# A change to a kernel

A Trainium2 kernel in raw Bass. Each change is traced through the code before it is run; then its result is given, and at the end why.

## The inputs

From the reference program:

~~~python
D_MODEL = 1024
BATCH = 1
SEQ = 1024
DEPTH = 1
GRID_W = 64
D_MIX = D_MODEL
GDN_WIDTH = D_MIX // 2
NA_WIDTH = D_MIX - GDN_WIDTH
GDN_HEAD_DIM = 128
GDN_HEADS = GDN_WIDTH // GDN_HEAD_DIM
NA_HEAD_DIM = 64
NA_HEADS = NA_WIDTH // NA_HEAD_DIM
CONV_WIDTH = 5
GDN_CHUNK = 64
GDN_CONV_CH = 3 * GDN_WIDTH
NA_WIN_R = 8
NA_WIN_C = 16
NA_QBLK_C = 16
NA_KSPAN_C = NA_QBLK_C + NA_WIN_C
D_FF = 4 * D_MODEL
DEEPNORM_ALPHA = (2 * DEPTH) ** 0.25
DEEPNORM_BETA = (8 * DEPTH) ** -0.25
LN_EPS = 1e-5
RMS_EPS = 1e-6
SPLIT_POINTS = (3 * GDN_WIDTH, 4 * GDN_WIDTH, 4 * GDN_WIDTH + 2 * GDN_HEADS, 4 * GDN_WIDTH + 4 * GDN_HEADS)
D_IN = 4 * GDN_WIDTH + 4 * GDN_HEADS + 3 * NA_WIDTH
_first_inputs = first_inputs
_narrow_inputs = first_inputs
HEAD_DIM = 64
N_HEADS = 8
N_KV_HEADS = 2
GQA_GROUP = N_HEADS // N_KV_HEADS
ATTN_WIDTH = N_HEADS * HEAD_DIM
KV_WIDTH = N_KV_HEADS * HEAD_DIM
CONV_WIDTH_2 = D_MODEL - ATTN_WIDTH
MIX_WIDTH = ATTN_WIDTH + CONV_WIDTH_2
WINDOW = 128
def setup_inputs(seed=0):
    out = dict(first_inputs(seed))
    for name, value in second_inputs(seed + 1).items():
        if name != "x":
            out[name + "_2"] = value
    for name, value in third_inputs(seed + 2).items():
        if name != "x":
            out[name + "_3"] = value
    return out
def setup_inputs(seed=0):
    import zlib
    import numpy as np
    out = dict(_drawn_inputs(seed))
    spreads = {}
    factors = {'meta_tokens_3': 5.038,
     'norm_mix_w_3': 3.19,
     'b_gate_3': 5.749,
     'gla_norm_w_3': 17.429,
     'norm_mlp_w_3': 8.0}
    for name, (base, spread) in spreads.items():
        noise = np.random.default_rng([zlib.crc32(name.encode()), seed]).standard_normal(out[name].shape)
        drawn = base * np.exp(spread * noise) if base else spread * noise
        out[name] = jnp.asarray(drawn.astype(out[name].dtype))
    for name, factor in factors.items():
        out[name] = (out[name] * factor).astype(out[name].dtype)
    return out
~~~

## The kernel

This version passes the check below. Parts that the changes do not touch are left out, as marked.

~~~python
from contextlib import ExitStack
import numpy as np
import concourse.bass as bass
from concourse import mybir
F32 = mybir.dt.float32
F32R = mybir.dt.float32r
I32 = mybir.dt.int32
ALU = mybir.AluOpType
ACT = mybir.ActivationFunctionType
AX = mybir.AxisListType
P = 128
D = 1024
DC = D // P
T = 1024
HALF = 512
TC = T // P
# ... lines 17 to 22 left out
ALPHA = 2.0 ** 0.25
# ... lines 24 to 27 left out
GH = 4
NH1 = 8
GRID = 64
# ... lines 31 to 56 left out
GDN_LEVELS = 7
# ... lines 58 to 65 left out
    for name, (first, width) in CONSTS.items():
# ... lines 67 to 78 left out
def lay_gdn_levels():
    s = np.arange(P)
    out = np.zeros((P, 2, P), np.float32)
    for d in range(2):
        for l in range(GDN_LEVELS):
            b, n = 1 << l, GRID >> l
            first = P - (P >> l)
# ... lines 86 to 92 left out
def build_program(nc, g):
    ctx = ExitStack()
    with ctx:
# ... lines 96 to 106 left out
        def sem(name):
            return ctx.enter_context(nc.semaphore(name))
# ... lines 109 to 137 left out
        ps = ctx.enter_context(nc.psum_tensor("ps", [P, 8, HALF], F32))
# ... lines 139 to 389 left out
        def ln_dve(dve, m):
# ... lines 391 to 395 left out
            for i in range(2):
                part = m.x[:, 4 * i:4 * i + 4, :]
# ... lines 398 to 406 left out
            def low(c):
# ... lines 408 to 411 left out
                ins = nc.vector.tensor_scalar(x, x, ALPHA, resb[:, m.res, c:c + 1], ALU.mult, ALU.add)
# ... lines 413 to 451 left out
        def rms_dve(dve, m):
# ... lines 453 to 459 left out
            def low(c):
                m.wait(dve, "hi", c + 1)
                nc.vector.tensor_tensor(a[:, m.half, 1, c, META:W], m.q[:, c % 6, :], a[:, m.half, 0, c, META:W].bitcast(F32),
                                        ALU.subtract).then_inc(m.s["split"], 1)
# ... lines 464 to 490 left out
        def last_act(act, m):
# ... lines 492 to 500 left out
            nc.scalar.activation(rs, ps[:, m.bank, :], ACT.Ln, bias=param(m.eps), scale=1.0 / D).then_inc(m.s["rs"], 1)
# ... lines 502 to 531 left out
        NL = GDN_LEVELS
        BAND = KR * GRID
# ... lines 534 to 553 left out
        n_bias = xs2.take("n_bias", [P, NP, 2 * KR - 1, GRID])
        n_mask = xs2.take("n_mask", [P, GRID])
        G_LOG, G_CUM, G_TOT, G_BETA, G_NEGDEC, G_KDEC, G_LAST, G_TMP = range(8)
        G_CUMB, G_NCUM = G_TOT, G_TMP
        def gate(i):
            return g_gates[:, i].rearrange("p d c h -> p (d c h)")
        x_res = [sem(f"x_res{h}") for h in range(2)]
        g_names = ["tap", "silu", "sq", "sum", "ln", "rs", "norm", "tr", "vt"]
        gp = {name: sem(f"gp_{name}") for name in g_names}
        g_pads, gg_in, gg_tr, gg, gg_act, gg_sum = (sem(name) for name in ["g_pads", "gg_in", "gg_tr", "gg", "gg_act", "gg_sum"])
        stored, nb_in, nb_rows, nb_done = sem("stored"), sem("nb_in"), sem("nb_rows"), sem("nb_done")
        nv_pe, nv_act, nv_dve = sem("nv_pe"), sem("nv_act"), sem("nv_dve")
        def ab1_act(act, u):
            nc.scalar.activation(g_ab[:, :], ps[0:16, u.bank:u.bank + 2, :].rearrange("p b n -> p (b n)"), ACT.Copy)\
                .then_inc(bank_free(u), 1)
        def cv1_act(act, u):
# ... lines 570 to 575 left out
            nc.scalar.activation(g_raw[:, 2:T + 2], banks(u.bank), ACT.Copy).then_inc(bank_free(u), 1)
        def store1_act(act, u):
            if u.nth:
                act.wait_ge(stored, 16 * u.nth)
            func = ACT.Silu if u.kind == "z1" else ACT.Copy
            nc.scalar.activation(staged[:, :], banks(u.bank), func).then_inc(bank_free(u), 1)
        def nk1_act(act, u):
# ... lines 583 to 585 left out
            nc.scalar.activation(n_k[:, u.j, :], banks(u.bank), ACT.Copy).then_inc(bank_free(u), 1)
# ... lines 587 to 602 left out
        def nv1_act(act):
            for b in range(0, TC, 2):
                act.wait_ge(nv_pe, b + 1)
                nc.scalar.activation(n_v[:, b, :], ps[:, b, :], ACT.Copy).then_inc(nv_act, 1)
# ... lines 607 to 614 left out
        def conv1_dve(dve, i):
# ... lines 616 to 618 left out
            if h >= 2:
                dve.wait_ge(gp["norm"], 2 * (h - 1))
                dve.wait_ge(gp["tr"], h - 1)
            for tap in range(NT):
                w = param("conv_w", NT * i + tap)
                if tap == 0:
                    ins = nc.vector.tensor_scalar(out[:, :], g_raw[:, 0:T], w, None, ALU.mult)
                else:
                    dve.wait_ge(gp["tap"], NT * i + tap)
                    ins = nc.vector.scalar_tensor_tensor(out[:, :], g_raw[:, tap:tap + T], w, out[:, :], op0=ALU.mult, op1=ALU.add)
                ins.then_inc(gp["tap"], 1)
# ... lines 630 to 654 left out
        def heads_act(act):
            for step in range(3 * GH + 3):
# ... lines 657 to 666 left out
                if t == 1:
                    rstd1_act(act, h, 0)
                    square1_act(act, h, 1)
                    act.wait_ge(gp["tr"], h + 1)
                    nc.scalar.activation(g_vt[:, :, h, :], banks(6).rearrange("p (c t) -> p c t", t=P), ACT.Copy).then_inc(gp["vt"], 1)
# ... lines 672 to 674 left out
        def heads_pe(pe):
            for step in range(3 * GH + 3):
# ... lines 677 to 685 left out
                if step >= 3 and t == 1:
# ... lines 687 to 693 left out
                    last.then_inc(gp["tr"], 1)
# ... lines 695 to 711 left out
        def gates_dve(dve):
            steps = [0]
            def step(ins):
                steps[0] += 1
                ins.then_inc(gg, 1)
# ... lines 717 to 740 left out
            step(nc.vector.tensor_tensor(gate(G_KDEC), gate(G_TOT), gate(G_CUM), ALU.subtract))
            yield
            dve.wait_ge(gg_act, 8)
            step(nc.vector.tensor_tensor(gate(G_CUMB), gate(G_CUM), gate(G_TMP), ALU.subtract))
# ... lines 745 to 771 left out
        g_gu, g_A, g_D, g_Dt, g_R = (both(name, [P, GH, P]) for name in ["g_gu", "g_A", "g_D", "g_Dt", "g_R"])
        n_of = work.take("n_of", [P, 5, NP, P])
        g_S, g_qd, g_kd, g_vn, g_dec = (both(name, [P, GH, P]) for name in ["g_S", "g_qd", "g_kd", "g_vn", "g_dec"])
        g_qk = both("g_qk", [P, 2, GH, P])
        slots_at = [x_at + 4 * DC * T + 8 * UNIT * z for z in range(SLOTS)]
        n_v = Region(slots_at[1], slots_at[3]).take("n_v", [P, TC, NP * P])
        n_ptr = Region(slots_at[0], slots_at[1])
        n_pt = [n_ptr.take(f"n_pt{c}", [P, KR // 2, P]) for c in range(NP)]
        n_zsq = Region(slots_at[0], slots_at[1]).take("n_zsq", [P, NP, GRID])
        n_last = Region(slots_at[3], slots_at[3] + 8 * UNIT)
        n_vx = [n_last.take(f"n_vx{j}", [P, NP * P]) for j in range(2)]
        n_z = n_last.take("n_z", [P, NP, P])
        n_small = n_last.take("n_small", [P, 8, NP])
        N_MAX, N_MAX2, N_NEG, N_SUM, N_INV, N_INV2, N_SS, N_R = range(8)
        gs_names = ["gu", "t1", "t0", "A", "qk", "qd", "R", "oe", "dec", "dm", "eg", "vn", "ident", "kd", "vb", "row", "kk", "kq", "kS", "V",
                    "o", "AT", "kt", "S", "su", "lev", "Dt", "D", "tr", "Q", "X"]
        gs = {name: sem(f"gs_{name}") for name in gs_names}
        na_names = ["s", "m", "neg", "p", "pt", "ptc", "inv", "av", "sq", "ss", "r", "z", "f", "of"]
        na = {name: sem(f"na_{name}") for name in na_names}
        n_zero = sem("n_zero")
        zq_in = [sem(f"zq_in{j}") for j in range(2)]
        vx_in = [sem(f"vx_in{j}") for j in range(2)]
        n_copied = sem("n_copied")
        z_in = sem("z_in")
        go = {name: sem(f"go_{name}") for name in ["sq", "sum", "ln", "rs", "norm", "end"]}
        def chunk_of(n, d):
            return n if d == 0 else TC - 1 - n
        def toks(c):
            return slice(P * c, P * c + P)
        def once(n, d):
            return 2 * n + d + 1
        def both_ways(n):
# ... lines 804 to 813 stand in the diff
            return 2 * (NL - 1) * n + 2 * (l - 1) + d + 1
        def four(t):
            return t.rearrange("p h x -> p (h x)")
        def gbank(d, i):
            return 3 * d + i
        def pbank(b):
            return ps[:, b, :].rearrange("p (h x) -> p h x", h=GH)
        def gmask(d, j):
            return g_mask[:, d, j, :].unsqueeze(1).to_broadcast([P, GH, P])
        def gcols(i, n, d):
            c = chunk_of(n, d)
            return g_gates[:, i, d, c, :].unsqueeze(2).to_broadcast([P, GH, P])
        def gcol(i, n, d, h):
# ... lines 827 to 832 stand in the diff
            return g_lev[:, d, first:first + n].unsqueeze(1).unsqueeze(3).to_broadcast([P, GH, n, 1 << l])
        STEPS = range(-1, TC)
        EARLY = 10
        def gdn_slots():
            return [(n, s) for n in STEPS for s in range(EARLY if n < 0 else 0, 14)] + [(TC, 0)]
        GDN_STEPS = len(gdn_slots())
        def gdn_pe(pe):
            def heads(b, lhsT, rhs, start=True, stop=True):
                for h in range(GH):
                    last = nc.tensor.matmul(pbank(b)[:, h, :], lhsT[:, h, :], rhs[:, h, :], start=start, stop=stop)
# ... lines 843 to 851 stand in the diff
                return last
            def step_out(m, d):
                pe.wait_ge(gs["vn"], last_once(m, d))
                pe.wait_ge(gs["qd"], once(m, d))
                for h in range(GH):
                    o = pbank(gbank(d, 1))[:, h, :]
                    nc.tensor.matmul(o, g_S[d][:, h, :], g_qd[d][:, h, :], start=True, stop=False)
                    last = nc.tensor.matmul(o, g_vn[d][:, h, :], g_qk[d][:, m % 2, h, :], start=False, stop=True)
                last.then_inc(gs["o"], 1)
            def step_turned(n, d):
                pe.wait_ge(gs["A"], once(n, d))
                turned(gbank(d, 2), g_A[d]).then_inc(gs["AT"], 1)
            pe.wait_ge(nv_act, 4)
            pe.wait_ge(nv_dve, 4)
            for n, s in gdn_slots():
# ... lines 867 to 870 left out
                if s == 0 and 0 < n < TC:
                    step_out(m, 0)
                    step_turned(n, 0)
                    step_turned(n, 1)
                    step_out(m, 1)
                    for d in range(2):
                        pe.wait_ge(gs["eg"], once(n, d))
                        pe.wait_ge(gs["t0"], once(n, d))
                        pe.wait_ge(gs["kd"], once(m, d))
                        heads(gbank(d, 0), g_kd[d], g_vn[d]).then_inc(gs["su"], 1)
                if s == 0 and n == TC:
                    step_out(m, 1)
                    step_out(m, 0)
# ... lines 884 to 909 stand in the diff
                        c = toks(chunk_of(n, d))
# ... lines 911 to 920 stand in the diff
                    for d in both_ways(n):
                        pe.wait_ge(gs["R"], once(n, d))
                        pe.wait_ge(gs["Dt"], level(n, d, NL - 1))
                        heads(gbank(d, 1), g_Dt[d], g_R[d]).then_inc(gs["V"], 1)
                if s == 13 and n + 1 < TC:
                    for d in range(2):
                        k = g_kT[:, :, toks(chunk_of(n + 1, d))]
                        heads(gbank(d, 2), k, k).then_inc(gs["kk"], 1)
                yield
        def gdn_act(act):
            for n, s in gdn_slots():
                m, l = n - 1, (s + 1) // 2
                if s == 0 and n < TC:
                    for d in range(2):
                        if n:
                            act.wait_ge(gs["V"], once(m, d))
                        nc.scalar.activation(g_Dt[d][:, :, :], const("ident").unsqueeze(1).to_broadcast([P, GH, P]), ACT.Copy)\
                            .then_inc(gs["ident"], 1)
                    for d in range(2):
                        act.wait_ge(gs["t0"], once(n, d))
                        for h in range(GH):
# ... lines 942 to 951 stand in the diff
                        for h in range(GH):
                            ins = nc.scalar.activation(g_R[d][:, h, :], g_vt[:, chunk_of(n, d), h, :], ACT.Copy, scale=gcol(G_BETA, n, d, h))
                        ins.then_inc(gs["vb"], 1)
                if s == 10 and n >= 0:
                    for d in range(2):
                        act.wait_ge(gs["kt"], once(n, d))
                        for h in range(GH):
                            ins = nc.scalar.activation(g_kd[d][:, h, :], pbank(gbank(d, 0))[:, h, :], ACT.Copy, scale=gcol(G_KDEC, n, d, h))
                        ins.then_inc(gs["kd"], 1)
                if s == 12 and n + 1 < TC:
                    for d in range(2):
                        act.wait_ge(gs["t1"], once(n + 1, d))
                        for h in range(GH):
                            t = g_dec[d][:, h, :]
                            ins = nc.scalar.activation(t, t, ACT.Exp, bias=gcol(G_CUMB, n + 1, d, h))
                        ins.then_inc(gs["dec"], 1)
                if s == 13:
                    for d in both_ways(n):
                        if n >= 0:
                            act.wait_ge(gs["V"], last_once(n, d))
                            nc.scalar.activation(four(g_vn[d][:, :, :]), ps[:, gbank(d, 1), :], ACT.Copy).then_inc(gs["vn"], 1)
                        if n + 1 < TC:
                            act.wait_ge(gs["t0"], once(n + 1, d))
                            nc.scalar.activation(four(g_R[d][:, :, :]), ps[:, gbank(d, 0), :], ACT.Exp).then_inc(gs["eg"], 1)
# ... lines 976 to 982 left out
        def gdn_dve(dve):
            unit_done(dve, nv1s[-1])
            for d in range(2):
                nc.vector.memset(g_S[d][:, :, :], 0.0).then_inc(gs["S"], 1)
            for n, s in gdn_slots():
                m, l = n - 1, (s + 1) // 2
                if s == 0 and n < TC:
                    for d in range(2):
                        dve.wait_ge(gs["AT"], once(n, d))
                        nc.vector.tensor_tensor(halves(g_gu[d][:, :, :], 0, 1 - d), halves(pbank(gbank(d, 2)), 0, 1 - d), lev_mask(0, d), ALU.mult)\
                            .then_inc(gs["lev"], 1)
                    for d in range(2):
                        dve.wait_ge(gs["ident"], once(n, d))
                        dve.wait_ge(gs["lev"], level(n, d, 0))
                        part = halves(g_Dt[d][:, :, :], 0, 1 - d)
                        nc.vector.tensor_tensor(part, part, halves(g_gu[d][:, :, :], 0, 1 - d), ALU.subtract).then_inc(gs["Dt"], 1)
                if s == 0 and n:
                    for d in both_ways(m):
                        dve.wait_ge(gs["o"], last_once(m, d))
                        out = g_o[:, :, toks(chunk_of(m, d))]
                        if m < TC // 2:
                            nc.vector.tensor_copy(out, pbank(gbank(d, 1))).then_inc(gs["oe"], 1)
                        else:
                            dve.wait_ge(gs["oe"], TC)
                            nc.vector.tensor_tensor(out, out, pbank(gbank(d, 1)), ALU.add).then_inc(gs["oe"], 1)
                if s == 0 and 0 < n < TC:
                    for d in range(2):
                        dve.wait_ge(gs["su"], once(m, d))
                        dve.wait_ge(gs["S"], once(m, d))
                        for h in range(GH):
                            ins = nc.vector.scalar_tensor_tensor(g_S[d][:, h, :], g_S[d][:, h, :], gcol(G_LAST, m, d, h),
                                                                 pbank(gbank(d, 0))[:, h, :], op0=ALU.mult, op1=ALU.add)
# ... lines 1015 to 1031 stand in the diff
                        nc.vector.tensor_tensor(g_qd[d][:, :, :], g_R[d][:, :, :], g_qT[:, :, toks(chunk_of(n, d))], ALU.mult)\
                            .then_inc(gs["qd"], 1)
                if s == 6 and n >= 0:
                    for d in range(2):
                        dve.wait_ge(gs["kS"], once(n, d))
                        dve.wait_ge(gs["vb"], once(n, d))
                        for h in range(GH):
                            ins = nc.vector.scalar_tensor_tensor(g_R[d][:, h, :], pbank(gbank(d, 0))[:, h, :], gcol(G_NEGDEC, n, d, h),
                                                                 g_R[d][:, h, :], op0=ALU.mult, op1=ALU.add)
                        ins.then_inc(gs["R"], 1)
                if s == 8 and n >= 0:
                    for d in range(2):
                        dve.wait_ge(gs["kq"], once(n, d))
                        dve.wait_ge(gs["dm"], once(n, d))
                        q = g_qk[d][:, n % 2]
                        nc.vector.tensor_tensor(q, pbank(gbank(d, 1)), q, ALU.mult).then_inc(gs["qk"], 1)
# ... lines 1048 to 1050 left out
                if s == 12 and n + 1 < TC:
                    for d in range(2):
                        dve.wait_ge(gs["row"], once(n + 1, d))
                        if n >= 0:
                            dve.wait_ge(gs["A"], once(n, d))
                        nc.vector.tensor_tensor(g_dec[d][:, :, :], gmask(d, 2), pbank(gbank(d, 0)), ALU.subtract).then_inc(gs["t1"], 1)
                    for d in range(2):
                        nc.vector.tensor_tensor(g_qk[d][:, (n + 1) % 2], pbank(gbank(d, 0)), gmask(d, 1), ALU.add).then_inc(gs["t0"], 1)
                if s == 13 and n + 1 < TC:
                    for d in range(2):
                        dve.wait_ge(gs["kk"], once(n + 1, d))
                        dve.wait_ge(gs["dec"], once(n + 1, d))
                        nc.vector.tensor_tensor(g_A[d][:, :, :], pbank(gbank(d, 2)), g_dec[d][:, :, :], ALU.mult).then_inc(gs["A"], 1)
# ... lines 1064 to 1068 left out
        RO = [2 * c + i for c in CHUNKS for i in range(2)]
# ... lines 1070 to 1079 left out
        def spans(k):
# ... lines 1081 to 1084 left out
            return [(GRID, BAND, r0, dr0), (0, GRID, r0 + KR - 1, dr0 + KR - 1)]
        def diagonals(t, width):
            return [(slice(GRID * j, GRID * j + GRID), t[GRID * j:GRID * j + GRID, :, width * j:width * (j + 1)]) for j in range(2)]
        def na_pe(pe):
            def score(k, c):
# ... lines 1090 to 1095 left out
                for t0, t1, row, _ in spans(k):
                    last = nc.tensor.matmul(ps[:, 6, t0:t1], n_zq[k % 2][:, c, :], n_k[:, c, row * GRID:row * GRID + t1 - t0], start=True, stop=True)
# ... lines 1098 to 1120 left out
            for i in range(GDN_STEPS):
                for k, p in na_rows(i):
# ... lines 1123 to 1138 left out
                    if p == 11:
                        pe.wait_ge(na["z"], k + 1)
                        for c in range(NP):
                            last = nc.tensor.matmul(ps[:, 7, c * GRID:(c + 1) * GRID], n_z[:, c, :], const("fold"), start=True, stop=True)
                        last.then_inc(na["f"], 1)
                yield
        def na_act(act):
            def chance(k, c):
                s = n_s[:, c, :]
                nc.scalar.activation(s, s, ACT.Exp, bias=n_small[:, N_NEG, c:c + 1], scale=float(GRID) ** -0.5,
                                     accum_out=n_small[:, N_SUM, c:c + 1]).then_inc(na["p"], 1)
            def turned(k, c):
                act.wait_ge(na["pt"], NP * k + c + 1)
                if k:
                    act.wait_ge(na["av"], NP * k)
                    act.wait_ge(na["ss"], k)
                nc.scalar.activation(n_pt[c][:, :, :].rearrange("p t x -> p (t x)"), ps[:, 6 + c % 2, :], ACT.Copy).then_inc(na["ptc"], 1)
            for i in range(GDN_STEPS):
                for k, p in na_rows(i):
# ... lines 1158 to 1163 left out
                    if p == 5:
                        chance(k, 2)
                        chance(k, 3)
                        turned(k, 0)
                        turned(k, 1)
                    if p == 6:
                        turned(k, 2)
                        turned(k, 3)
                    if p == 9:
                        act.wait_ge(na["av"], NP * k + NP)
                        for j, (part, block) in enumerate(diagonals(ps[:, 7, :].rearrange("p (c x) -> p c x", c=NP), GRID)):
                            ins = nc.scalar.activation(n_zsq[part, :, :], block, ACT.Square)
                        ins.then_inc(na["sq"], 1)
                    if p == 10:
                        act.wait_ge(na["ss"], k + 1)
                        nc.scalar.activation(n_small[:, N_R, :], n_small[:, N_SS, :], ACT.Ln, bias=param("eps6"), scale=1.0 / GRID)\
# ... lines 1180 to 1182 left out
                    if p == 11:
                        act.wait_ge(na["f"], k + 1)
                        c, part = RO[k] // 2, RO[k] % 2
                        cols = slice(GRID * part, GRID * part + GRID)
                        if c in HELD:
                            out = n_of[:, HELD[c], :, cols]
                        else:
                            act.wait_ge(gs["kq"], 2 * free_after(c) + 2)
                            act.wait_ge(gs["kt"], 2 * free_after(c) + 2)
                            out = g_kT[:, :, toks(c)][:, :, cols]
                        nc.scalar.activation(out, ps[:, 7, 0:NP * GRID].rearrange("p (c x) -> p c x", c=NP), ACT.Copy, scale=param("na_g"))\
                            .then_inc(na["of"], 1)
                yield
        def na_dve(dve):
            def biased(k, c):
# ... lines 1198 to 1200 left out
                for j, (t0, t1, _, dr) in enumerate(spans(k)):
                    bias = n_bias[:, c, dr:dr + (t1 - t0) // GRID, :].rearrange("p r x -> p (r x)")
                    ins = nc.vector.tensor_tensor_reduce(n_s[:, c, t0:t1], ps[:, 6, t0:t1], bias, 1.0, -3.0e38, op0=ALU.add, op1=ALU.max,
                                                         accum_out=n_small[:, N_MAX + j, c:c + 1])
                ins.then_inc(na["m"], 1)
            nc.vector.memset(n_z[:, :, :], 0.0).then_inc(n_zero, 1)
            for i in range(GDN_STEPS):
                for k, p in na_rows(i):
                    if p < 4:
                        biased(k, p)
                    if p == 3:
# ... lines 1212 to 1215 left out
                        nc.vector.tensor_scalar(n_small[:, N_NEG, :], n_small[:, N_MAX, :], -float(GRID) ** -0.5, None, ALU.mult).then_inc(na["neg"], 1)
# ... lines 1217 to 1219 left out
                    if p == 9:
# ... lines 1221 to 1223 left out
                        nc.vector.tensor_reduce(n_small[:, N_SS, :], n_zsq[:, :, :], AX.X, ALU.add).then_inc(na_inv2, 1)
                        dve.wait_ge(na_inv2, 2 * k + 2)
                        nc.vector.tensor_tensor(n_small[:, N_SS, :], n_small[:, N_SS, :], n_small[:, N_INV2, :], ALU.mult).then_inc(na["ss"], 1)
                    if p == 10:
# ... lines 1228 to 1235 left out
                        for j, (part, block) in enumerate(diagonals(n_z, GRID)):
                            inv = n_small[part, N_INV2, :].unsqueeze(2).to_broadcast([GRID, NP, GRID])
                            ins = nc.vector.tensor_tensor(block, out[part, :, GRID * j:GRID * j + GRID], inv, ALU.mult)
                        ins.then_inc(na["z"], 1)
                yield
        na_odd, na_inv2, na_comb = sem("na_odd"), sem("na_inv2"), sem("na_comb")
        OUT_CHUNKS = [3, 4, 2, 5, 1, 0, 6, 7]
# ... lines 1243 to 1257 left out
        def out_sq(act, i, done):
            act.wait_ge(gs["oe"], done)
            nc.scalar.activation(squares(i), g_o[:, :, toks(OUT_CHUNKS[i])], ACT.Square).then_inc(go["sq"], 1)
        def out_sum(pe, i, bank):
            pe.wait_ge(go["sq"], i + 1)
            nc.tensor.matmul(ps[:, bank, :], const("ones"), four(squares(i)), start=True, stop=True).then_inc(go["sum"], 1)
        def out_rs(act, i, bank):
            act.wait_ge(go["sum"], i + 1)
            nc.scalar.activation(four(squares(i)), ps[:, bank, :], ACT.Ln, bias=param("eps6"), scale=1.0 / P).then_inc(go["ln"], 1)
            act.wait_ge(go["ln"], i + 1)
            nc.scalar.activation(squares(i), squares(i), ACT.Exp, scale=-0.5).then_inc(go["rs"], 1)
        def out_norm(dve, i):
            part = g_o[:, :, toks(OUT_CHUNKS[i])]
            dve.wait_ge(go["rs"], i + 1)
            nc.vector.scalar_tensor_tensor(part, part, param("gdn_g"), squares(i), op0=ALU.mult, op1=ALU.mult).then_inc(go["norm"], 1)
            dve.wait_ge(go["norm"], i + 1)
            dve.wait_ge(z_in, 32 * (i // 2) + 32 if i < IN_LOOP else 16 * TC)
            nc.vector.tensor_tensor(part, part, g_qT[:, :, toks(OUT_CHUNKS[i])], ALU.mult).then_inc(go["end"], 1)
# ... lines 1276 to 1298 left out
        def mix1_hi(act, h, places):
            for c in (MIX_ORDER[i] for i in places):
                nc.scalar.activation(a[:, h, 0, c, META:W], mixT[:, c, h * HALF:(h + 1) * HALF], ACT.Copy).then_inc(mix_hi[h], 1)
        def mix1_lo(dve, h, places):
            for i in places:
                c = MIX_ORDER[i]
                dve.wait_ge(mix_hi[h], i + 1)
                nc.vector.tensor_tensor(a[:, h, 1, c, META:W], mixT[:, c, h * HALF:(h + 1) * HALF], a[:, h, 0, c, META:W].bitcast(F32),
                                        ALU.subtract).then_inc(mix_ready[h], 1)
# ... lines 1308 to 1358 left out
        def bias_dve(dve):
            dve.wait_ge(stored, 16 * 2 * GH)
            for i in range(2):
                ins = nc.vector.memset(n_zq[i][:, :, :], 0.0)
# ... lines 1363 to 1369 left out
        def queries_sp(sp, k):
            if k >= 2:
                sp.wait_ge(na["s"], NP * (k - 1))
            for j in range(2):
                part = slice(GRID * j, GRID * j + GRID)
                sp.dma_start(n_zq[k % 2][part, :, part], g["nq1"][:, part, GRID * RO[k]:GRID * RO[k] + GRID].rearrange("c p t -> p c t"))\
                    .then_inc(zq_in[k % 2], 16)
        def odd_v_sp(sp, i):
# ... lines 1378 to 1380 left out
            for j, b in enumerate([(r0 + KR - 1) // 2, (r0 - 1) // 2]):
                part = slice(GRID * j, GRID * j + GRID)
# ... lines 1383 to 1415 left out
        HQ, KV, GQ, HD, WIN = 8, 2, 4, 64, 128
# ... lines 1417 to 1451 left out
        NQK = GQ + 1
        def t5_pool(pool):
# ... lines 1454 to 1458 left out
            for i in range(HQ):
                part = slice(P // HQ * i, P // HQ * (i + 1))
# ... lines 1461 to 1576 left out
        SWA_STEPS = SWA_PERIOD * HB + 2
        def keys_of(b):
            return slice(WIN, 2 * WIN) if b == 0 else slice(0, 2 * WIN)
        def swa_pe(pe, h):
            w = s_w[h]
            def turn(b, c):
                pe.wait_ge(sa["p"], sa0["p"] + HQ * b + 2 * c + 2)
                first = 1 if b == 0 else 0
# ... lines 1585 to 1589 left out
            def weigh(b, n, c):
                pe.wait_ge(sa["ptc"], sa0["ptc"] + 4 * b + c + 1)
                first = 1 if b == 0 else 0
# ... lines 1593 to 1604 left out
            for n in range(HB):
# ... lines 1606 to 1615 left out
                for i in range(HQ):
                    v, gq = i % 2, i // 2
                    rows = slice(HD * v, HD * v + HD)
                    at0 = 256 * (gq % 2)
                    last = nc.tensor.matmul(ps[:, 4 + gq // 2 + 2 * v, at0 + ks.start:at0 + ks.stop], s_q[rows, gq, n * P:(n + 1) * P],
                                            s_k[rows, n * P + ks.start:n * P + ks.stop], start=True, stop=True)
# ... lines 1622 to 1643 left out
        def swa_act(act, h):
            w = s_w[h]
            def exps(b, first):
                ks = keys_of(b)
                act.wait_ge(sa["neg"], sa0["neg"] + 2 * b + 2)
                for i in range(first, first + 4):
                    nc.scalar.activation(w["p"][:, i, ks], w["s"][:, i, ks], ACT.Exp, bias=s_small[:, S_NEG, i:i + 1],
                                         accum_out=s_small[:, S_SUM, i:i + 1]).then_inc(sa["p"], 1)
            def copies(b, c):
# ... lines 1653 to 1656 left out
                nc.scalar.activation(out, src, ACT.Copy).then_inc(sa["ptc"], 1)
# ... lines 1658 to 1678 left out
        def swa_dve(dve, h):
# ... lines 1680 to 1685 left out
            for n in range(HB):
# ... lines 1687 to 1695 left out
                nc.vector.tensor_reduce(s_small[:, S_M, :], w["s"][:, :, ks], AX.X, ALU.max).then_inc(sa["max"], 1)
# ... lines 1697 to 1699 left out
                nc.vector.tensor_tensor(s_small[:, S_SINK, :], sinks, s_small[:, S_MAX, :], ALU.subtract).then_inc(sa["neg"], 1)
# ... lines 1701 to 1811 left out
        LP, LK, LV = 2, 64, P
# ... lines 1813 to 1828 left out
        L_LAST, L_WAIT = range(2)
# ... lines 1830 to 1832 left out
        first = Region(vt_at, lop.stop)
        metaT = first.take("metaT", [P, DC, META])
        m_sq = first.take("m_sq", [P, DC, META])
        m_y = first.take("m_y", [P, DC, META])
        m_rs = first.take("m_rs", [P, META])
# ... lines 1838 to 1844 left out
            r.at = arena + h * a_half
            w.update({"e": pair("e", [P, LP, P]), "ql": pair("ql", [P, LP, P]), "kl": pair("kl", [P, LP, P]),
                      "A": pair("A", [P, GH, P])})
            w.update({name: r.take(f"l_{name}{h}", [P, LP, P]) for name in ["eb", "qd", "ke", "ket"]})
            return w
        l_w = [gla_tiles(h) for h in range(2)]
        l_in = sem("l_in")
        meta = sem("meta")
        l_gate, l_scan, l_meta = sem("l_gate"), sem("l_scan"), sem("l_meta")
        k_tap, k_saved = sem("k_tap"), sem("k_saved")
        gl_names = ["diff", "neg", "kdiff", "exp", "eb", "last", "ke", "lq", "lk", "lA", "pred", "qd", "ked", "tr", "ketc", "out", "osc", "su", "end",
                    "sq", "sum", "ln", "rs", "norm", "mixed"]
        gl_old = [(gs[name], 2 * TC) for name in gs_names[17:23]] + [(gs[name], 2 * NL * TC) for name in ("lev", "Dt")]
        gl_old += [(gs[name], 2 * (NL - 1) * TC) for name in ("D", "tr", "Q", "X")]
        gl_old += [(na[name], NP * ROWS) for name in ("s", "m", "p", "pt", "ptc", "av")]
        gl_old += [(na[name], ROWS) for name in ("neg", "inv", "sq", "ss", "z", "f", "of")]
        gl = {name: old for name, (old, _) in zip(gl_names, gl_old)}
        gl0 = {name: count for name, (_, count) in zip(gl_names, gl_old)}
        def gla_pool(pool):
            pool.wait_ge(sa["end"], sa0["end"] + 2 * HB)
            pool.wait_ge(c_tap, 2 * CC * CK)
            nc.gpsimd.dma_start(metaT[:, :, :], g["meta"]).then_inc(l_in, 16)
            nc.gpsimd.dma_start(l_wg[:, :], g["w_gate"]).then_inc(l_in, 16)
            nc.gpsimd.dma_start(l_mask[:, :, :], g["gla_consts"]).then_inc(l_in, 16)
        META_STEPS = 4
        def meta_pe(pe):
            yield
            pe.wait_ge(meta, 1)
            for c in range(DC):
# ... lines 1874 to 1877 left out
        def meta_act(act):
# ... lines 1879 to 1882 left out
            nc.scalar.activation(m_rs[:, :], ps[:, 6, 0:META], ACT.Ln, bias=param("eps6"), scale=1.0 / D).then_inc(meta, 1)
# ... lines 1884 to 1887 left out
            nc.scalar.activation(a[:, 0, 0, :, 0:META], m_y[:, :, :], ACT.Copy).then_inc(meta, 1)
            yield
            yield
        def meta_dve(dve):
# ... lines 1892 to 1900 left out
            nc.vector.tensor_tensor(a[:, 0, 1, :, 0:META], m_y[:, :, :], a[:, 0, 0, :, 0:META].bitcast(F32), ALU.subtract).then_inc(meta, 1)
            yield
            yield
        def span3(u):
            return slice(0, W) if u.meta else slice(META, W)
        def view3(u, t):
            return split_out(t[:, 0:W]) if u.meta else t[:, META:W]
        def r3_act(act, u):
            if u.meta:
                nc.scalar.activation(split_out(l_gr[:, 0:W]), unit_out(u)[0:16], ACT.Copy).then_inc(bank_free(u), 1)
            else:
                nc.scalar.activation(l_gr[:, META:W], ps[0:16, u.bank, :], ACT.Copy).then_inc(bank_free(u), 1)
# ... lines 1913 to 1920 left out
        def c3_act(act, u):
# ... lines 1922 to 1925 left out
            nc.scalar.activation(view3(u, k_u[u.j % 2][:, SK - 1:]), unit_out(u), ACT.Copy).then_inc(bank_free(u), 1)
# ... lines 1927 to 1950 left out
        def v3_act(act, u):
            if u.j >= 2:
                own_free(act, vts3[u.half][u.j - 2])
            if u.meta:
                nc.scalar.activation(l_v16[:, u.j, :], ps[:, u.bank, 0:META], ACT.Copy)
                nc.scalar.activation(l_vf[:, u.j % 2, 0:W // 2 - META], ps[:, u.bank, META:W // 2], ACT.Copy)
                nc.scalar.activation(l_vf[:, u.j % 2, W // 2 - META:HALF], ps[:, u.bank + 1, 0:W // 2], ACT.Copy).then_inc(bank_free(u), 1)
            else:
                nc.scalar.activation(l_vf[:, u.j % 2, :], ps[:, u.bank, :], ACT.Copy).then_inc(bank_free(u), 1)
# ... lines 1960 to 1966 left out
        def vt3_act(act, u):
# ... lines 1968 to 1971 left out
            if u.meta:
                nc.scalar.activation(l_vm[:, u.j * LV:(u.j + 1) * LV], ps[0:META, u.bank + 1, 0:P], ACT.Copy)
            nc.scalar.activation(l_vt[:, :, u.j * LV:(u.j + 1) * LV], ps[:, u.bank, :].rearrange("p (c x) -> p c x", c=HB), ACT.Copy)\
                .then_inc(bank_free(u), 1)
        def k3_act(act, u):
            if u.j == 0:
                act.wait_ge(l_scan, 2 * u.half + 2)
            nc.scalar.activation(view3(u, l_k[:, u.j, :]), unit_out(u), ACT.Copy).then_inc(bank_free(u), 1)
        def q3_act(act, u):
            if u.j == 0:
                own_free(act, vts3[u.half][GH - 1])
            nc.scalar.activation(l_q[:, u.j, :], ps[:, u.bank, :], ACT.Copy).then_inc(bank_free(u), 1)
# ... lines 1984 to 1990 left out
        def gate3_act(act, h):
            s = slice(0, W) if h == 0 else slice(META, W)
# ... lines 1993 to 2000 left out
        def gate3_dve(dve, h):
            s = slice(0, W) if h == 0 else slice(META, W)
# ... lines 2003 to 2008 left out
            nc.vector.scalar_tensor_tensor(l_t[:, :, s], l_t[:, :, s], 0.0, l_a[:, :, s], op0=ALU.min, op1=ALU.subtract).then_inc(l_gate, 1)
# ... lines 2010 to 2012 left out
            for j in range(LP):
                for t0, t1 in ([(0, META)] if h == 0 else []) + spans:
                    ins = nc.vector.tensor_tensor_scan(l_b[:, j, t0:t1], const("ones")[:, 0:t1 - t0], l_t[:, j, t0:t1], 0.0,
                                                       ALU.mult, ALU.add)
                ins.then_inc(l_scan, 1)
# ... lines 2018 to 2035 left out
        def state_act(act):
# ... lines 2037 to 2042 left out
            nc.scalar.activation(ket[0:META, :, :].rearrange("p j x -> p (j x)"), ps[0:META, 7, 0:LP * P], ACT.Copy).then_inc(l_meta, 1)
            yield
            yield
        def state_dve(dve):
# ... lines 2047 to 2049 left out
            nc.vector.tensor_tensor(ke[:, :, 0:META], l_b[:, :, META - 1:META].to_broadcast([P, LP, META]), l_b[:, :, 0:META],
                                    ALU.subtract).then_inc(l_meta, 1)
# ... lines 2052 to 2057 left out
            for j in range(LP):
                for i in range(2):
                    rows = slice(LK * i, LK * i + LK)
                    ins = nc.vector.tensor_copy(l_S[rows, j, :], ps[rows, 6, j * 256 + i * LV:j * 256 + (i + 1) * LV])
            ins.then_inc(l_meta, 1)
# ... lines 2063 to 2073 left out
        def gla_pe(pe, h):
            w = l_w[h]
            def level(n, c, l):
                pe.wait_ge(gl["lq"], gl0["lq"] + each(n, LL + 1, l))
                if l < LL:
                    pe.wait_ge(gl["lk"], gl0["lk"] + each(n, LL, l))
                if l >= 2:
                    pe.wait_ge(gl["pred"], gl0["pred"] + each(n, LL + 1, l - 2))
                if l == 2:
                    pe.wait_ge(gl["ketc"], gl0["ketc"] + each(n))
                if l == 0 and n:
                    pe.wait_ge(gl["osc"], gl0["osc"] + n)
                if l == 1 and n:
                    pe.wait_ge(gl["end"], gl0["end"] + n)
                for i in range(GH):
                    rows = slice(LK * (i % 2), LK * (i % 2) + LK)
                    keys = w["kl"][l % 2][rows, i // 2, :] if l < LL else l_k[rows, i // 2, META + c * P:META + (c + 1) * P]
                    last = nc.tensor.matmul(quarter(4 + 2 * (l % 2), i), keys, w["ql"][l % 2][rows, i // 2, :], start=True, stop=True)
                last.then_inc(gl["lA"], 1)
            def output(n, c):
# ... lines 2094 to 2097 left out
                for i in range(GH):
                    rows = slice(LK * (i % 2), LK * (i % 2) + LK)
                    nc.tensor.matmul(quarter(4, i), l_vt[:, c, i * LV:(i + 1) * LV], w["A"][n % 2][:, i, :], start=True, stop=False)
                    last = nc.tensor.matmul(quarter(4, i), l_S[rows, i // 2, :], w["qd"][rows, i // 2, :], start=False, stop=True)
# ... lines 2102 to 2105 left out
                last.then_inc(gl["su"], 1)
            for c in range(HB):
# ... lines 2108 to 2115 left out
                for t in range(GLA_PERIOD):
                    if t == 3:
# ... lines 2118 to 2121 left out
                        last.then_inc(gl["tr"], 1)
# ... lines 2123 to 2127 left out
        def gla_act(act, h):
            w = l_w[h]
            for c in range(HB):
                n = HB * h + c
                tok = slice(META + c * P, META + (c + 1) * P)
                for t in range(GLA_PERIOD):
# ... lines 2134 to 2145 left out
                    if t == 3:
                        act.wait_ge(gl["tr"], gl0["tr"] + each(n))
                        nc.scalar.activation(w["ket"][:, :, :].rearrange("p j x -> p (j x)"), ps[:, 4, 0:LP * P], ACT.Copy).then_inc(gl["ketc"], 1)
                    yield
            yield
        def gla_dve(dve, h):
            w = l_w[h]
            scale = float(LK) ** -0.5
            def finish(n, c):
                dve.wait_ge(gl["out"], gl0["out"] + each(n))
                nc.vector.tensor_copy(by_bank(w["of"][:, :, c * P:(c + 1) * P]), two_banks(4)).then_inc(gl["osc"], 1)
                dve.wait_ge(gl["su"], gl0["su"] + each(n))
                dve.wait_ge(gl["last"], gl0["last"] + each(n))
                for j in range(LP):
                    for i in range(2):
                        rows = slice(LK * i, LK * i + LK)
                        ins = nc.vector.scalar_tensor_tensor(l_S[rows, j, :], l_S[rows, j, :], l_small[rows, L_LAST, j:j + 1],
                                                             ps[rows, 6 + j, i * LV:(i + 1) * LV], op0=ALU.mult, op1=ALU.add)
                ins.then_inc(gl["end"], 1)
            def away(n, b, l):
# ... lines 2166 to 2171 left out
                for j in range(LP):
                    view = b[:, j, :].rearrange("p (n x) -> p n x", x=2 * m)
                    r = view[:, :, m - 1:m].to_broadcast([P, P // (2 * m), 2 * m])
                    ins = nc.vector.tensor_tensor(e[:, j, :].rearrange("p (n x) -> p n x", x=2 * m), view, r, ALU.subtract)
                ins.then_inc(gl["diff"], 1)
# ... lines 2177 to 2310 left out
        def proj3_half(h):
# ... lines 2312 to 2316 left out
            def side(kind, j, matmuls):
                u = Unit(kind, None, h, j, pool="fg", meta=m)
                u.matmuls = matmuls
                return u
# ... lines 2321 to 2450 left out
        def block2(h):
# ... lines 2452 to 2457 left out
            done = NQK + 2
            steps += steps_p
            block = alone(((("swa", h),), SWA_STEPS))
# ... lines 2461 to 2503 left out
        last = [(u, ()) for u in mlp3[1]]
# ... lines 2505 to 2537 left out
        block = ctx.enter_context(nc.Block())
# ... lines 2539 to 2618 left out
def kernel(**inputs):
# ... lines 2620 to 2638 left out
    def first(w):
# ... lines 2640 to 2648 left out
    def paired(v):
        v = np.asarray(v)
        first = v[:512].reshape((2, 4, 64) + v.shape[1:]).swapaxes(0, 1).reshape(v[:512].shape)
# ... lines 2652 to 2659 left out
    def rows(v):
        return np.broadcast_to(np.asarray(v).reshape(1, -1), (P, np.asarray(v).size))
# ... lines 2662 to 2703 left out
~~~

## The check

Each version is built for the chip and then run in the instruction-level simulator with its race detector on. The run must end, and the outputs must be finite and agree with the reference within bounds. A version can fail by a data race, a semaphore race, a deadlock, NaN or inf, wrong values, a read of memory that it has not written, or a refusal by the build. The simulator fills memory that was never written with NaN and refuses most reads of bytes that still belong to an earlier tile.

## Change 1, to the kernel above

~~~diff
--- before.py
+++ after.py
@@ -804,10 +804,8 @@
             return (1, 0) if n == TC - 1 else (0, 1)
         def last_once(n, d):
             return once(n, 1 - d if n == TC - 1 else d)
-        def turn_bank(d, l):
-            return gbank(d, 2 if l == 1 else 0)
-        def cross_bank(d, l):
-            return gbank(d, 1 if l == 1 else 2)
+        def side(d):
+            return slice(GRID * d, GRID * d + GRID)
         def level(n, d, l):
             return 2 * NL * n + 2 * l + d + 1
         def upper(n, d, l):
@@ -827,6 +825,12 @@
             return g_gates[:, i, d, chunk_of(n, d), h:h + 1]
         def halves(t, l, which):
             return t.rearrange("p h (n a b) -> p h n a b", a=2, b=1 << l)[:, :, :, which, :]
+        def quads(d):
+            first = GRID * d + 32 * d
+            return slice(first, first + 32), slice(first + 32 - 64 * d, first + 64 - 64 * d)
+        def quarters(l):
+            n = GRID >> l + 1
+            return [(slice(GRID * i, GRID * i + GRID), slice(n * i, n * i + n)) for i in range(2)]
         def lev_mask(l, d):
             n = GRID >> l
             first = P - (P >> l)
@@ -843,9 +847,18 @@
                 return last
             def half_heads(b, lhsT, rhs, l, which):
                 for h in range(GH):
-                    last = nc.tensor.matmul(halves(pbank(b), l, which)[:, h], lhsT[:, h, :], halves(rhs[:, :, :], l, which)[:, h],
-                                            start=True, stop=True)
+                    for part, pairs in quarters(l):
+                        last = nc.tensor.matmul(halves(pbank(b), l, which)[part, h, pairs], lhsT[part, h, part],
+                                                halves(rhs[:, :, :], l, which)[part, h, pairs], start=True, stop=True)
                 return last
+            def last_level(i, lhsT, rhs, rows, done):
+                for h in range(GH):
+                    for d in range(2):
+                        part = side(rows(d))
+                        last = nc.tensor.matmul(pbank(gbank(d, i))[side(d), h, side(1 - d)], lhsT[d][part, h, side(d)],
+                                                rhs[d][part, h, side(1 - d)], start=True, stop=True)
+                        if h == GH - 1:
+                            last.then_inc(done, 1)
             def turned(b, src):
                 for h in range(GH):
                     last = nc.tensor.transpose(pbank(b)[:, h, :], src[:, h, :], const("ident"))
@@ -884,26 +897,25 @@
                 if 1 <= s <= 12 and s % 2 and n >= 0:
                     for d in range(2):
                         pe.wait_ge(gs["Dt"], level(n, d, l - 1))
-                        if l == 2:
-                            pe.wait_ge(gs["S"], once(n, d))
-                        if l == 4:
-                            pe.wait_ge(gs["R"], once(n, d))
-                        if l == 6:
-                            pe.wait_ge(gs["kd"], once(n, d))
-                        turned(turn_bank(d, l), g_Dt[d]).then_inc(gs["tr"], 1)
-                    for d in range(2):
                         if l == 1 and n:
                             pe.wait_ge(gs["oe"], once(m, d))
                         if l == 5:
                             pe.wait_ge(gs["qk"], once(n, d))
-                        half_heads(gbank(d, 1), g_A[d], g_Dt[d], l, 1 - d).then_inc(gs["Q"], 1)
+                        if l < NL - 1:
+                            half_heads(gbank(d, 1), g_A[d], g_Dt[d], l, 1 - d).then_inc(gs["Q"], 1)
+                    if l == NL - 1:
+                        last_level(1, g_A, g_Dt, lambda d: 1 - d, gs["Q"])
                 if 1 <= s <= 12 and s % 2 == 0 and n >= 0:
                     for d in range(2):
                         pe.wait_ge(gs["lev"], level(n, d, l))
                         pe.wait_ge(gs["D"], upper(n, d, l))
-                        half_heads(cross_bank(d, l), g_D[d], g_gu[d], l, 1 - d).then_inc(gs["X"], 1)
+                        if l < NL - 1:
+                            half_heads(gbank(d, 2), g_D[d], g_gu[d], l, 1 - d).then_inc(gs["X"], 1)
+                    if l == NL - 1:
+                        last_level(2, g_D, g_gu, lambda d: d, gs["X"])
                 if s == 6 and n >= 0:
                     for d in range(2):
+                        pe.wait_ge(gs["S"], once(n, d))
                         heads(gbank(d, 0), g_kT[:, :, toks(chunk_of(n, d))], g_S[d]).then_inc(gs["kS"], 1)
                 if s == 8 and n >= 0:
                     for d in range(2):
@@ -911,10 +923,13 @@
                         heads(gbank(d, 1), g_kT[:, :, c], g_qT[:, :, c]).then_inc(gs["kq"], 1)
                 if s == 10 and n >= 0:
                     for d in range(2):
+                        pe.wait_ge(gs["R"], once(n, d))
                         turned(gbank(d, 0), g_kT[:, :, toks(chunk_of(n, d))]).then_inc(gs["kt"], 1)
                 if s == 12 and n + 1 < TC:
                     for d in range(2):
                         pe.wait_ge(gs["gu"], once(n + 1, d))
+                        if n >= 0:
+                            pe.wait_ge(gs["kd"], once(n, d))
                         nc.tensor.matmul(ps[:, gbank(d, 0), :], const("ones"), four(g_vn[d][:, :, :]), start=True, stop=True)\
                             .then_inc(gs["row"], 1)
                 if s == 13 and n >= 0:
@@ -942,10 +957,11 @@
                             q = g_qk[d][:, n % 2, h, :]
                             ins = nc.scalar.activation(q, q, ACT.Exp, bias=gcol(G_NCUM, n, d, h))
                         ins.then_inc(gs["dm"], 1)
-                if 1 <= s <= 12 and s % 2 and n >= 0:
-                    for d in range(2):
-                        act.wait_ge(gs["tr"], upper(n, d, l))
-                        nc.scalar.activation(four(g_D[d][:, :, :]), ps[:, turn_bank(d, l), :], ACT.Copy).then_inc(gs["D"], 1)
+                if s == 11 and n >= 0:
+                    act.wait_ge(gs["Q"], upper(n, 1, l))
+                    for d in range(2):
+                        nc.scalar.activation(g_gu[d][side(d), :, side(1 - d)], pbank(gbank(d, 1))[side(d), :, side(1 - d)], ACT.Copy)\
+                            .then_inc(gs["lev"], 1)
                 if s == 4 and n >= 0:
                     for d in range(2):
                         act.wait_ge(gs["qd"], once(n, d))
@@ -1015,17 +1031,26 @@
                         ins.then_inc(gs["S"], 1)
                 if 1 <= s <= 12 and s % 2 and n >= 0:
                     for d in range(2):
-                        dve.wait_ge(gs["Q"], upper(n, d, l))
-                        if l == 1:
-                            dve.wait_ge(gs["Dt"], level(n, d, 0))
-                        nc.vector.tensor_tensor(halves(g_gu[d][:, :, :], l, 1 - d), halves(pbank(gbank(d, 1)), l, 1 - d), lev_mask(l, d), ALU.mult)\
-                            .then_inc(gs["lev"], 1)
+                        dve.wait_ge(gs["Dt"], level(n, d, l - 1))
+                        if l < NL - 1:
+                            nc.vector.transpose(four(g_D[d][:, :, :]), four(g_Dt[d][:, :, :])).then_inc(gs["D"], 1)
+                        else:
+                            upper_rows, lower_rows = quads(d)
+                            nc.vector.transpose(g_D[d][lower_rows, :, upper_rows], g_Dt[d][upper_rows, :, lower_rows]).then_inc(gs["D"], 1)
+                    for d in range(2):
+                        if l < NL - 1:
+                            dve.wait_ge(gs["Q"], upper(n, d, l))
+                            nc.vector.tensor_tensor(halves(g_gu[d][:, :, :], l, 1 - d), halves(pbank(gbank(d, 1)), l, 1 - d), lev_mask(l, d), ALU.mult)\
+                                .then_inc(gs["lev"], 1)
                 if 1 <= s <= 12 and s % 2 == 0 and n >= 0:
+                    if l == NL - 1:
+                        dve.wait_ge(gs["X"], upper(n, 1, l))
                     for d in range(2):
                         dve.wait_ge(gs["X"], upper(n, d, l))
-                        dve.wait_ge(gs["Dt"], level(n, d, l - 1))
-                        part = halves(g_Dt[d][:, :, :], l, 1 - d)
-                        nc.vector.tensor_tensor(part, part, halves(pbank(cross_bank(d, l)), l, 1 - d), ALU.subtract).then_inc(gs["Dt"], 1)
+                        for part, pairs in quarters(l) if l < NL - 1 else [(side(d), slice(0, 1))]:
+                            block = halves(g_Dt[d][:, :, :], l, 1 - d)[part, :, pairs]
+                            ins = nc.vector.tensor_tensor(block, block, halves(pbank(gbank(d, 2)), l, 1 - d)[part, :, pairs], ALU.subtract)
+                        ins.then_inc(gs["Dt"], 1)
                 if s == 3 and n >= 0:
                     for d in range(2):
                         dve.wait_ge(gs["eg"], once(n, d))
~~~

### Trace

1. Hunks in order.
 - `turn_bank` and `cross_bank` go; `side(d)` names 64 rows.
 - `quads(d)` and `quarters(l)` are added.
 - `half_heads` is split into two 64-row matmuls; `last_level` is new and increments `Q` or `X`.
 - The PE odd step loses `turned(...).then_inc(gs["tr"], 1)` and the waits on `S`, `R`, `kd`. X always goes to bank `gbank(d, 2)`.
 - Those waits reappear at s == 6, s == 10 and s == 12.
 - ACT loses its wait on `gs["tr"]` and its copy into `g_D`. At s == 11 it copies bank `gbank(d, 1)` into `g_gu` and increments `lev`.
 - DVE gains `nc.vector.transpose` into `g_D`, skips the level-6 mask, and subtracts by quarter.

2. Does the blockwise transpose give D? The VectorE page of the Trainium skill says DVE transposes 32×32 blocks independently. At l = 1 to 5 `g_Dt` holds diagonal blocks of 2, 4, 8, 16, 32 with zeros elsewhere, since ACT wrote the identity. Each nonzero lies inside a diagonal 32×32 block, so transposing in place within the grid is the full transpose.

3. At l = 6 the blocks are 64 wide. `quads(0)` is (0:32, 32:64); `quads(1)` has first = 96, giving (96:128, 64:96). For d = 0 the update writes second-half columns, so `g_Dt[0:32, 32:64]` is the new block, and its transpose goes to `g_D[32:64, 0:32]`. For d = 1, `g_Dt[96:128, 64:96]` goes to `g_D[64:96, 96:128]`. The diagonal 32-blocks kept from l = 5 are unchanged by the level-5 update. Level 6 reads D only in `[side(d), side(d)]`, so all needed values are present. The transpose has one SBUF input, so the two-input quadrant hang does not apply.

4. Quarter matmuls. `GRID >> l + 1` parses as `GRID >> (l + 1)`: 16 pairs at l = 1, 1 at l = 5. Each 64-row side holds that many pairs, so the slices fit. DVE still reads all 128 rows of `halves(pbank(gbank(d, 1)), l, 1 - d)`; the cross-side columns are not rewritten. What do they hold? Banks 1 and 4 carry older full-bank products (V, o, kq; before the first trip the n_v matmuls that `nv1_act` and its partner drain). These are finite leftovers, to be multiplied by a mask whose values stand in unprinted lines; a level mask would be zero there.

5. Row tiles. `half_heads` uses rows 0:64 into output partitions 0:64 and rows 64:128 into 64:128 of one bank. The PSUM page reports collisions per bank and quadrant, with different quadrants clean, and these are disjoint. `last_level` for Q uses rows 64:128 into bank 1 partitions 0:64, and rows 0:64 into bank 4 partitions 64:128: separate banks.

6. Moved waits. `S` before kS: S counts 2 from the memsets, then 2 per n, so `once(1, 0)` = 3 is the first update at n = 1. R before kt covers DVE's read of bank 0. `kd` before row covers ACT's read of bank 0, guarded for n = -1. On the last trip, n = 7, there is no row, but ACT's level-6 `lev` increment follows kd on the ACT queue and PE waits for it in X.

7. Does `lev` from two engines race? DVE gives 12 per n (levels 0 to 5), ACT 2, total 14, matching `level`. ACT's pair waits for level-6 Q, which PE issues after the level-5 `lev` waits. DVE's next `lev` at n + 1 comes after its wait `X >= upper(n, 1, 6)`, and PE's X waited for both ACT increments. No other increment can fill those counts. ACT's overwrite of `g_gu` follows PE's level-5 X reads, through Q. `Q` and `X` still total 96: 2 × 6 × 8, with `last_level` giving d = 0 then d = 1 at h = 3. `D` also stays at 96, now from DVE.

8. What about `gs["tr"]`? It stays in `gs_names`, and its only wait in the loop goes with its increment. Before the change the count was six odd steps, two directions, eight chunks: 96, exactly `2 * (NL - 1) * TC`. After it, the printed code increments it zero times in the scan.

9. Does anything rely on that 96? `gl_old += [(gs[name], 2 * (NL - 1) * TC) for name in ("D", "tr", "Q", "X")]` is untouched. Positions: `gs_names[17:23]` fills 0 to 5 (kq, kS, V, o, AT, kt); `lev`, `Dt` are 6 and 7; `D` is 8; `tr` is 9. In `gl_names`, position 9 is `lA` (diff, neg, kdiff, exp, eb, last, ke, lq, lk, lA). Thus `gl["lA"]` is `gs["tr"]` and `gl0["lA"]` = 96.

10. Following it: `level` in `gla_pe` ends with `last.then_inc(gl["lA"], 1)`, now starting from 0. The consumer of the level product, which yields `pred`, stands in left-out lines. Every printed gl wait has the form `gl0[...] + each(...)`, so a wait on `lA` would ask for at least 97. PE cannot run on to 97: at l = 2 it waits `gl["pred"] >= gl0["pred"] + each(n, LL + 1, 0)`, and pred needs the consumer. PE would stop, with the consumer waiting for 97.

11. Could a left-out line make up the 96? The old total already came to 96 from the removed line alone, so another increment would have spoilt the passing version's offset. The diff alters no such line.

12. Weighing. The scan itself traces clean; its least certain points are the stale columns of step 4 and the 3-D operand of the level-6 transpose, on which the Trainium skill does not say more. The lost 96 counts of `gs["tr"]` are certain on every schedule and starve the first `lA` wait of the third block. The forecast is a hang in the gated linear attention, with PE waiting on `pred` and the reader of the scores waiting on `lA`.

Verdict before the run: it deadlocks (chance of passing: 4 in 100).

### Result

The version deadlocked.

~~~text
DeadlockException: Deadlock detected!
simulate(): machine quiescent with 26 timeline(s) still parked — deadlock:
  core 0 I-15298: parked on SemWait { wait: SyncWait { sync_type: semaphore, id: 201, ant_name: Some("gs_Q"), wait_mode: sem_ge_imm, wait_value: Some(97), wait_reg: None }, receive_overhead_ns: 29 }
  core 0 I-24967: parked on SemWait { wait: SyncWait { sync_type: semaphore, id: 190, ant_name: Some("gs_kS"), wait_mode: sem_ge_imm, wait_value: Some(20), wait_reg: None }, receive_overhead_ns: 8 }
[cut]
~~~

## Trying a fix

Steps 8 to 10 found it. `gs_Q` at 97 is PE's wait on `gl["pred"]`, base 96 plus 1; `gs_kS` at 20 fits `gl["neg"]`, base 16 plus 4, a later wait. `gl["lA"]` is `gs["tr"]`, now 0 against a base of 96, so that base must become 0.

~~~diff
--- before.py
+++ after.py
@@ -1881,5 +1881,5 @@
                     "sq", "sum", "ln", "rs", "norm", "mixed"]
         gl_old = [(gs[name], 2 * TC) for name in gs_names[17:23]] + [(gs[name], 2 * NL * TC) for name in ("lev", "Dt")]
-        gl_old += [(gs[name], 2 * (NL - 1) * TC) for name in ("D", "tr", "Q", "X")]
+        gl_old += [(gs[name], 0 if name == "tr" else 2 * (NL - 1) * TC) for name in ("D", "tr", "Q", "X")]
         gl_old += [(na[name], NP * ROWS) for name in ("s", "m", "p", "pt", "ptc", "av")]
         gl_old += [(na[name], ROWS) for name in ("neg", "inv", "sq", "ss", "z", "f", "of")]
~~~

With base 0, the first `lA` increment can satisfy the reader that yields `pred`, and PE's wait for 97 can clear. The list keeps its 25 pairs, so no later name moves to another semaphore; `D`, `Q` and `X` still end at 96. The remaining risks were hidden by the hang: wrong values from the stale columns or the level-6 transpose, or a left-out line with its own count for `tr`. Neither looks likely. Chance of passing: 88 in 100.

The patched version passed the check.

The run confirms that the third block completes once `lA` counts from 0; the patched version was not run on a chip. The patch cures the fault: it states the true final count of `gs["tr"]`, adds no order and gives up nothing of the change. The message names no engine, so "PE's wait" is a likely reading. The forecast's reader of `lA` stands in left-out lines. No other printed base needs mending.

## Why change 1 failed

A wait on a reused semaphore must start from the count that its earlier use really leaves. The rule comes from the code, which adds `gl0` to waits on the semaphores in `gl`. Before the change, the transposes on PE supplied exactly the 96 that the table stated for `tr`. A chip would hang too (not run), since nothing supplies the missing counts.

The trace in hindsight. Steps 8 to 10 decided it. The message also shows that the scan had finished, so steps 6 and 7 did not hide an earlier deadlock.

One sentence is false, without effect on the verdict: step 10 says that every printed gl wait has the form `gl0[...] + each(...)`, but the printed waits on `osc` and `end` in `level` add plain `n`. Step 10 rested on left-out lines for the consumer of `lA`.

The doubts on stale columns (step 4) and the 3-D transpose operand (step 12) are settled, for the simulator only, by the patched version, which passed. Step 5 left out the PSUM page's warning about different row tiles in one bank; this result does not test it.

To carry over. When a change alters how many increments a semaphore gets, search for later code that reuses that semaphore, under its own or another name, with a fixed starting count, and recompute that count.
